# A change to a kernel

A Trainium2 kernel in raw Bass. Each change is traced through the code before it is run; then its result is given, and at the end why.

## The inputs

From the reference program:

~~~python
D_MODEL = 1024
BATCH = 1
SEQ = 512
DEPTH = 1
RET_HEADS = D_MODEL // 256
RET_QK_DIM = D_MODEL
RET_V_DIM = 2 * D_MODEL
RET_HEAD_QK = RET_QK_DIM // RET_HEADS
RET_HEAD_V = RET_V_DIM // RET_HEADS
RET_CHUNK = 128
ROPE_BASE = 10000.0
GN_EPS = 1e-5
CONV_DIM = D_MODEL
CONV_WIDTH = 31
LN_EPS = 1e-5
RMS_EPS = 1e-6
IN_SPLITS = (RET_QK_DIM, RET_QK_DIM, RET_V_DIM, RET_V_DIM, CONV_DIM, CONV_DIM, CONV_DIM, D_MODEL, D_MODEL)
IN_WIDTH = sum(IN_SPLITS)
MEM_LEN = 256
EPS = 1e-6
HEAD_DIM = 64
ATTN_WIDTH = D_MODEL // 2
ATTN_Q_HEADS = ATTN_WIDTH // HEAD_DIM
ATTN_KV_HEADS = 2
ATTN_REP = ATTN_Q_HEADS // ATTN_KV_HEADS
KV_WIDTH = ATTN_KV_HEADS * HEAD_DIM
WINDOW = 128
ATTN_BLOCK = 128
SGU_WIDTH = D_MODEL - ATTN_WIDTH
SGU_GROUP_DIM = 64
SGU_GROUPS = SGU_WIDTH // SGU_GROUP_DIM
SGU_CHUNK = 128
IN_WIDTH_2 = ATTN_WIDTH + 2 * KV_WIDTH + 2 * SGU_WIDTH
X_HEADS = 4
X_HEAD_DIM = D_MODEL // X_HEADS
N_GROUPS = 4
EXPERTS_PER_GROUP = 8
TOP_K = 2
MOE_BLOCK = 256
def setup_inputs(seed=0):
    out = dict(first_inputs(seed))
    for name, value in second_inputs(seed + 1).items():
        if name != "x":
            out[name + "_2"] = value
    return out
def setup_inputs(seed=0):
    import zlib
    import numpy as np
    out = dict(_drawn_inputs(seed))
    spreads = {}
    factors = {'conv_b': 4.25,
     'conv_ln_g': 4.19,
     'conv_ln_b': 8.0,
     'post_norm_g': 3.744,
     'q_norm_2': 2.953,
     'attn_sinks_2': 4.419,
     'sgu_norm_2': 4.14,
     'out_norm_sgu_2': 2.86,
     'norm_cross_2': 6.414,
     'norm_mem_2': 5.247,
     'cq_norm_2': 5.503,
     'ck_norm_2': 5.935,
     'norm_ffn_2': 8.0}
    for name, (base, spread) in spreads.items():
        noise = np.random.default_rng([zlib.crc32(name.encode()), seed]).standard_normal(out[name].shape)
        drawn = base * np.exp(spread * noise) if base else spread * noise
        out[name] = __import__('jax').numpy.asarray(drawn.astype(out[name].dtype))
    for name, factor in factors.items():
        out[name] = (out[name] * factor).astype(out[name].dtype)
    return out
~~~

## The kernel

This version passes the check below. Parts that the changes do not touch are left out, as marked.

~~~python
from contextlib import ExitStack
import concourse.bass as bass
import numpy as np
from concourse import mybir
P = 128
S = 512
D = 1024
MT = S // P
KT = D // P
HEADS, HQK, HV = 4, 256, 512
TAPS = 31
WIN_COLS = (1024, 1024, 2048, 2048, 1024, 1024, 1024, 1024, 1024)
# ... lines 13 to 17 left out
GROUPS, PER_GROUP = 4, 8
EXPERTS, FF = GROUPS * PER_GROUP, 512
SLOTS = 64
MAX_BLOCKS = EXPERTS + (2 * S - 1) // SLOTS + 1
# ... lines 22 to 24 left out
ARENA = 21740
# ... lines 26 to 33 left out
def const_table():
# ... lines 35 to 39 left out
    parts = [
        ("ident", np.eye(P)),
        ("before", (p[:, None] < p[None, :])),
# ... lines 43 to 56 left out
    at = 0
# ... lines 58 to 67 left out
class Stage:
    def __init__(self, base, uses):
        self.base = list(base)
        self.places = [k % len(base) for k in range(uses)] if isinstance(uses, int) else list(uses)
        self.per = [self.places.count(b) for b in range(len(base))]
    def place(self, k):
        return self.places[k]
    def before(self, k, i=0):
        b = self.places[k]
        return i * self.per[b] + (self.base[b] + self.places[:k].count(b))
def stages(n, plan):
    base, out = [0] * n, {}
    for name, uses, steps in plan:
        out[name] = st = Stage(base, uses)
        base = [b + steps * p for b, p in zip(base, st.per)]
    return out
class Chain:
# ... lines 85 to 92 left out
        self.at, self.per = self.base + self.count, per
        self.base, self.count = i * per + self.at, 0
    def leave(self, steps):
        assert self.count == self.per, (self.count, self.per)
        self.base, self.count = (self.at + self.per * steps, 0) if steps else (None, 0)
# ... lines 98 to 114 left out
BANK_PLAN = [
# ... lines 116 to 126 left out
    ("moe", 6, 1),
]
CHUNK_PLAN = [
# ... lines 130 to 132 left out
    ("xv", (1,), 1), ("xk", (0, 1), 1), ("out2", (0, 1), 1), ("xq", (0, 1), 1), ("xv_rest", (0,), 1), ("xout", (1, 0), 1), ("moe", 3, 1),
# ... lines 134 to 159 left out
ROWS = TAPS + 3 + 5 + 3
FFN_COL = TAPS + 7
LOGITS = 8 + EXPERTS
BLOCK2_COLS = 5
def build(nc, a, out):
    banks, chunks = stages(8, BANK_PLAN), stages(3, CHUNK_PLAN)
    ctx = ExitStack()
    with ctx:
        def sb(name, shape, dt=F32):
            return ctx.enter_context(nc.sbuf_tensor(name, shape, dt))
        def sem(name):
            return ctx.enter_context(nc.semaphore(name))
        ring = sb("ring", [P, 3, 4096])
# ... lines 173 to 181 left out
        def piece_parts(n):
            return parts[:, (n - 2) % 5] if (n - 2) % 5 < 4 else fifth_part
        small = sb("small", [P, 512])
        arena = sb("arena", [P, ARENA])
# ... lines 186 to 190 left out
        def carve(shape, at=None):
            n = int(np.prod(shape))
            lo = taken[0] if at is None else at
            assert lo + n <= ARENA, (lo, n)
            if at is None:
                taken[0] = lo + n
            v = arena[:, lo:lo + n]
            if len(shape) == 2:
                v = v.rearrange("p (a b) -> p a b", a=shape[0])
            if len(shape) == 3:
                v = v.rearrange("p (a b c) -> p a b c", a=shape[0], b=shape[1])
            return v
# ... lines 203 to 219 left out
        apad = carve([TAPS - 1 + S])
# ... lines 221 to 223 left out
        conv_sum, ln_rstd = carve([S], at=ARENA - S), carve([S], at=ARENA - 2 * S)
# ... lines 225 to 241 left out
        x = carve([MT, D], at=ARENA - MT * D)
# ... lines 243 to 261 left out
        sgu_w = ring[:, 2, 0:8 * P].rearrange("p (g n) -> p g n", g=8)
        sgu_wT = ring[:, 2, 8 * P:16 * P].rearrange("p (g n) -> p g n", g=8)
# ... lines 264 to 266 left out
        assert second_free + 4 * S <= ARENA - MT * D
        mem = carve([MM, D], at=0)
        memT = ring[:, 2, MM * D:MM * D + KT * MEM].rearrange("p (t n) -> p t n", t=KT)
        xv_tok = ring[:, 2, 0:MM * D].rearrange("p (m d) -> p m d", m=MM)
# ... lines 271 to 275 left out
        assert taken[0] <= ARENA - MT * D
# ... lines 277 to 284 left out
        assert taken[0] <= ARENA - MT * D
# ... lines 286 to 292 left out
        loc = carve([MT, 8])
        top_group, top = carve([MT, 8]), carve([MT, 8])
        counts_over = carve([EXPERTS, S // SLOTS - 1])
        place_e = carve([MT, EXPERTS])
        e_tmp = carve([2 * MT, EXPERTS])
        slot_oh = carve([2 * MT, SLOTS])
        block_is = carve([2 * MT, 64])
        block_oh = carve([2 * MT, 64])
        expert_free = taken[0]
        h3T = carve([KT, S], at=expert_free)
        xg = carve([D])
        t_h, hid = carve([FF]), carve([FF])
        y_blk = carve([D])
        taken[0] = expert_free + KT * S
        y_low = carve([D])
# ... lines 308 to 313 stand in the diff
        top_i = sb("top_i", [P, MT, 8], U32)
        dest_i = sb("dest_i", [P, 3, 2 * MT], I32)
        slot_tok = sb("slot_tok", [SLOTS, 64], U32)
        idx = sb("idx", [SLOTS, 1], U32)
        idx_out = sb("idx_out", [SLOTS, 1], U32)
        plan_row = sb("plan_row", [1, P], I32)
        n_steps = sb("n_steps", [1, 1], I32)
        conv_dram = nc.dram_tensor("conv_dram", [P, KT, S], F32).ap()
        gates_dram = nc.dram_tensor("gates_dram", [KT, P, 2, S], F32).ap()
        h3_rows = nc.dram_tensor("h3_rows", [S, D], F32).ap()
        ps = ctx.enter_context(nc.psum_tensor("ps", [P, 8, 512], F32))
        bank_filled = [sem(f"bank{b}_filled") for b in range(8)]
        bank_drained = [sem(f"bank{b}_drained") for b in range(8)]
        weights_landed = [sem(f"weights{s}_landed") for s in range(3)]
        weights_used = [sem(f"weights{s}_used") for s in range(3)]
        const_in, cols_in, x_in, c_in, pos_in, rows_in = (sem(n) for n in (
            "const_in", "cols_in", "x_in", "c_in", "pos_in", "rows_in"))
# ... lines 331 to 359 left out
        ffn_in, h3_stored, gate_in, gate_ready = (sem(n) for n in (
            "ffn_in", "h3_stored", "gate_in", "gate_ready"))
        h3T_even = sem("h3T_even_ready")
# ... lines 363 to 367 left out
        half_landed = [sem(f"expert_half{n}_landed") for n in range(6)]
        piece_hi = sem("piece_hi_ready")
# ... lines 370 to 374 left out
        pool_own, actT_hi, h3T_ready = sem("pool_own"), sem("actT_hi_ready"), sem("h3T_ready")
# ... lines 376 to 378 left out
        out_done = sem("out_done")
# ... lines 380 to 399 left out
        def row(v, n=None):
            return v.rearrange("(o n) -> o n", o=1)
# ... lines 402 to 407 left out
        def piece_released(eng, g):
            if g in PIECE_FILLS:
                stage, k = PIECE_FILLS[g]
                eng.wait_ge(bank_filled[banks[stage].place(k)], banks[stage].before(k) + 1)
            else:
                eng.wait_ge(piece_used[g % 4], PIECE_USES[g])
        block = ctx.enter_context(nc.Block())
        @block.sync
        def _(sp):
            def chunk(stage, j, halves, i=0):
                st = chunks[stage]
                s, n = st.place(j), st.before(j, i)
                if not (isinstance(n, int) and n == 0):
                    sp.wait_ge(weights_used[s], n)
                for dst, src in halves(ring[:, s, :]):
                    sp.dma_start(dst, src).then_inc(weights_landed[s], 16)
            def pair(r, src):
                k, n = src.shape[1], src.shape[2]
                v = r[:, 0:k * n].rearrange("p (k n) -> p k n", k=k)
                return [(v[:, 0:k // 2, :], src[:, 0:k // 2, :]), (v[:, k // 2:k, :], src[:, k // 2:k, :])]
# ... lines 428 to 466 left out
            def mix_chunk(j):
                src = (w_ret[:, 0:KT], w_ret[:, KT:], w_conv)[j // 2]
                stage, use = ("mix", j) if j < 3 else ("mix_rest", j - 3)
                chunk(stage, use, lambda r: pair(r, src[:, :, j % 2 * 512:(j % 2 + 1) * 512]))
# ... lines 471 to 498 left out
            for dst, v in ((qn_row, "q_norm_2"), (kn_row, "k_norm_2"), (sgun_row, "sgu_norm_2"), (sink_row, "attn_sinks_2")):
                sp.dma_start(dst, row(a[v]).partition_broadcast(P)).then_inc(gains_in, 16)
            sp.wait_ge(weights_used[2], chunks["moe"].before(2))
            sp.dma_start(sgu_w, a["sgu_w_2"].rearrange("g i j -> i g j")).then_inc(sguw_in, 16)
            project("xv", tiles(a["w_cv_2"])[:, :, 0:512])
            for stage, w in (("xk", "w_ck_2"), ("out2", "w_out_2")):
                project(stage, tiles(a[w]))
            sp.wait_ge(actT_ready, 7 * KT)
            for dst, v in ((cqn_row, "cq_norm_2"), (ckn_row, "ck_norm_2")):
                sp.dma_start(dst, row(a[v]).partition_broadcast(P)).then_inc(mem_in, 16)
            sp.dma_start(ffn_row, row(a["norm_ffn_2"]).partition_broadcast(P)).then_inc(ffn_in, 16)
            sp.dma_start(wr[:, :, 0:GROUPS], tiles(a["w_router_group_2"])).then_inc(ffn_in, 16)
            for g in range(GROUPS):
                lo = 8 + g * PER_GROUP
                sp.dma_start(wr[:, :, lo:lo + PER_GROUP], tiles(a["w_router_expert_2"][g])).then_inc(ffn_in, 16)
            project("xq", tiles(a["w_cq_2"]))
# ... lines 515 to 524 stand in the diff
                        else:
                            for c in range(2):
                                sp.wait_ge(piece_split[4 * j + 2 * n + c], before)
                    sp.dma_start(dst, half).then_inc(half_landed[2 * j + n], 16)
            for j in (0, 1, 2):
                if j == 2:
                    sp.wait_ge(actT_ready, 9 * KT)
                sp.wait_ge(weights_used[j], chunks["moe"].before(j))
                expert_weights(j, 0)
# ... lines 534 to 552 stand in the diff
        def _(pe):
            def landed(stage, j, i=0):
                st = chunks[stage]
                pe.wait_ge(weights_landed[st.place(j)], (st.before(j, i) + 1) * 32)
                return ring[:, st.place(j), :]
            def bank(stage, k, i=0):
                st = banks[stage]
                n = st.before(k, i)
                if not (isinstance(n, int) and n == 0):
                    pe.wait_ge(bank_drained[st.place(k)], n)
                return ps[:, st.place(k), :]
            def filled(stage, k, last):
                last.then_inc(bank_filled[banks[stage].place(k)], 1)
            def product(o, lhs, rhs):
                for k, (l, r) in enumerate(zip(lhs, rhs)):
# ... lines 568 to 577 left out
            def project(stage, srcT, mtiles, widths, rows_wait=None):
                k = 0
                for j, n in enumerate(widths):
                    r = landed(stage, j)
                    w = r[:, 0:KT * n].rearrange("p (k n) -> p k n", k=KT)
                    for m in range(mtiles):
# ... lines 584 to 586 left out
                        mm.then_inc(bank_filled[banks[stage].place(k)], 1)
# ... lines 588 to 600 left out
            def split_project(stage, widths, g, first_bank=0, ready=None, beside=None):
                k = first_bank
                for n in widths:
                    ks = 1024 // n
                    for q in range(KT // ks):
                        w = split(g).rearrange("p h (k n) -> p h k n", k=ks)
                        for m in range(MT):
                            o = bank(stage, k + m) if q == 0 else ps[:, banks[stage].place(k + m), :]
                            for c in range(ks):
                                t = q * ks + c
                                if ready is not None and k == first_bank and m == 0:
                                    pe.wait_ge(actT_ready, ready + t + 1)
                                mm = split_product(o[:, 0:n], hi_lo(actT[:, :, t, m * P:(m + 1) * P]),
                                                   hi_lo(w[:, :, c, :]), t == 0, t == KT - 1)
                            if q == KT // ks - 1:
                                filled(stage, k + m, mm)
                        piece_done(g, mm)
                        if beside is not None:
                            beside(q)
# ... lines 620 to 626 stand in the diff
                pe.transpose(o[:, t * nrow:(t + 1) * nrow], colrows[:, t * P:(t + 1) * P], ident[0:nrow, 0:nrow])
            filled("columns", 0, pe.transpose(o[:, KT * nrow:KT * nrow + 8], sgub_rows[:, :], ident[0:8, 0:8]))
            pe.wait_ge(h0_ready, MT)
            for t in range(KT):
                turn("hT", t, [h0[:, m, t * P:(t + 1) * P] for m in range(MT)])
            o = bank("mod", 0)
            for g in range(4):
                pe.wait_ge(ada_ready, g + 1)
                n = 2 if g < 3 else 1
                for c in range(4):
                    mm = product(o[:, 4 * g + c:4 * g + c + 1], [ada_sum[:, 2 * g + q, c * P:(c + 1) * P] for q in range(n)],
                                 [cst("ones")[:, 0:1]] * n)
            filled("mod", 0, mm)
            def conv_weights(n):
                return split(n).rearrange("p h (k n) -> p h k n", k=KT)
# ... lines 642 to 656 left out
            def four_tiles(outs, k0, g, ready=None):
                for q in range(4):
                    w = split(g + q).rearrange("p h (k n) -> p h k n", k=2)
                    for k in range(4):
                        o = ps[:, banks[outs].place(k0 + k), :] if q else bank(outs, k0 + k)
                        for c in range(2):
                            if ready is not None and k == 0:
# ... lines 664 to 730 left out
            def turn_rows(stage, src, n):
                pe.wait_ge(row_ready, n * MT)
                for t in range(KT):
                    turn(stage, t, [src[:, m, t * P:(t + 1) * P] for m in range(MT)])
# ... lines 735 to 808 left out
            for half, stage in enumerate(("xqT", "xqT_rest")):
                pe.wait_ge(xq_ready, 1 + half)
                for c in range(4):
                    t = 4 * half + c
                    turn(stage, c, [xq_tok[:, m, t * P:(t + 1) * P] for m in range(MT)])
                if half == 0:
# ... lines 815 to 837 left out
            def logits(t):
                pe.wait_ge(h3T_ready if t % 2 else h3T_even, t // 2 + 1)
                for m in range(MT):
                    o = ps[:, banks["route"].place(m), :] if t else bank("route", m)
# ... lines 842 to 852 left out
            product(o[:, 0:MT * EXPERTS], [cst("before"), cst("ones")],
# ... lines 854 to 862 left out
            pe.wait_ge(plan_col_ready, 1)
            filled("route", 5, pe.transpose(bank("route", 5)[0:1, 0:P], plan_col, ident))
            def turn_slots(stage, k, rows, n, i=0):
                o = bank(stage, k, i)
                pe.nop().then_inc(settled, 1)
                for q in range(n):
                    mm = pe.transpose(o[:, q * SLOTS:(q + 1) * SLOTS], rows[0:SLOTS, :].rearrange("s (p t) -> s t p", t=n)[:, q, :],
                                      ident[0:SLOTS, 0:SLOTS])
                filled(stage, k, mm)
            pe.wait_ge(plan_ready, 2)
            steps = pe.snap(pe.value_load(n_steps[0:1, 0:1], min_val=EXPERTS - 1, max_val=MAX_BLOCKS - 1))
            pe.wait_ge(xg_in, 16)
            turn_slots("moe0", 0, xg, KT)
            def up(stage, b, i=0):
                st = banks[stage]
# ... lines 878 to 885 stand in the diff
                    if n == 4:
                        o = bank(stage, 2, i)
                    pe.wait_ge(piece_split[n], b + 1)
                    w = piece_parts(n)
                    for c in range(2):
                        t = 2 * (n % 4) + c
                        half = slice(c * 512, (c + 1) * 512)
                        if n < 4:
                            mm = split_product(o[0:SLOTS, :], [xgT[:, t, h, :] for h in range(2)], [w[:, h, half] for h in range(2)],
                                               t == 0, t == KT - 1)
                        else:
                            rows = xgT[:, t].rearrange("p h s -> p (h s)")
                            pe.matmul(o, rows, w[:, 0, half], start=t == 0, stop=False)
                            mm = pe.matmul(o, rows, w[:, 1, half], start=False, stop=t == KT - 1)
                    if n % 4 == 3:
                        filled(stage, 1 + n // 4, mm)
                    else:
                        mm.then_inc(up_used, 1)
                pe.wait_ge(xg_in, (b + 2) * 16)
                turn_slots(stage, 0, xg, KT, i)
            def down(c):
                st = banks["moe"]
                ys = [bank("moe", 4 + g, c) for g in range(2)]
                pe.wait_ge(bank_drained[st.place(3)], st.before(3, c))
                for n in range(4):
                    pe.wait_ge(piece_split[8 + n], c + 1)
                    w = piece_parts(8 + n)
                    for g in range(2):
                        rows = hidT[:, n].rearrange("p h s -> p (h s)")
                        pe.matmul(ys[g], rows, w[:, 0, g * 512:(g + 1) * 512], start=n == 0, stop=False)
                        mm = pe.matmul(ys[g], rows, w[:, 1, g * 512:(g + 1) * 512], start=False, stop=n == 3)
                        if n == 3:
                            filled("moe", 4 + g, mm)
                    if n < 3:
                        mm.then_inc(down_used, 1)
            def turn_hidden(stage, b, i=0):
                pe.wait_ge(hid_ready, b + 1)
                turn_slots(stage, 3, hid, 4, i)
            up("moe_first", 0)
            pe.wait_ge(block_w_ready, 1)
# ... lines 926 to 935 stand in the diff
            own = Chain(act, act_own)
            def full(stage, k, i=0):
                st = banks[stage]
                act.wait_ge(bank_filled[st.place(k)], st.before(k, i) + 1)
                return ps[:, st.place(k), :]
            def drained(stage, k, ins):
                ins.then_inc(bank_drained[banks[stage].place(k)], 1)
            def release(stage, j):
                act.nop().then_inc(weights_used[chunks[stage].place(j)], 1)
            split_to = [0]
            def ahead(upto):
                for g in range(split_to[0], upto):
                    stage, j, k, _ = PIECE_CHUNK[g]
                    st = chunks[stage]
                    if k == 0:
                        act.wait_ge(weights_landed[st.place(j)], (st.before(j) + 1) * 32)
                    if g >= 4:
                        piece_released(act, g - 4)
                    act.copy(parts[:, g % 4, 0, :], ring[:, st.place(j), k * 1024:(k + 1) * 1024]).then_inc(dense_hi, 1)
                split_to[0] = max(upto, split_to[0])
            sets = [0]
            def roots(src, dst, eps_col, scale=1.0):
                sets[0] += 1
# ... lines 959 to 965 stand in the diff
                act.dma_start(colrows[at:at + v.shape[0], :], v).then_inc(cols_in, 16)
                at += v.shape[0]
            act.dma_start(colrows[at:at + 1, 0:512], row(a["out_norm_attn_2"])).then_inc(cols_in, 16)
            act.dma_start(colrows[at:at + 1, 512:], row(a["out_norm_sgu_2"])).then_inc(cols_in, 16)
            at += 1
            act.dma_start(colrows[at:at + 1, :], row(a["norm_ffn_2"])).then_inc(cols_in, 16)
            at += 1
            act.dma_start(colrows[at:at + 1, :], a["pre_norm_g"]).then_inc(cols_in, 16)
            for k in range(2):
                act.dma_start(colrows[at + 1 + k:at + 2 + k, :], a["b_ada"][:, k * D:(k + 1) * D]).then_inc(cols_in, 16)
            act.dma_start(sgub_rows[:, :], a["sgu_b_2"]).then_inc(cols_in, 16)
            act.wait_ge(x_in, 16)
            for m in range(MT):
                own(act.activation(h0[:, m, :], x0[:, m, :], ACT.Square, accum_out=st_ms[:, m:m + 1]))
                own.wait()
# ... lines 981 to 985 left out
            def take_T(stage, col):
                for t in range(KT):
                    o = full(stage, t)
                    kw = {} if col is None else {"scale": cols[:, t, col:col + 1]}
                    act.activation(actT[:, 0, t, :], o, ACT.Copy, **kw).then_inc(actT_hi, 1)
            def weigh(i, lo, hi):
# ... lines 992 to 995 left out
                for k in range(lo, hi):
                    j = TAPS - POOL_TAPS + k
                    act.activation(products[:, k, :], apad[:, j:j + S], ACT.Copy,
                                   scale=cols[:, i, j:j + 1]).then_inc(products_ready, 1)
            for t in range(KT):
                own(act.copy(x0T[:, t, :], full("hT", t)))
# ... lines 1002 to 1040 left out
            def high_T(srcs):
                for t, v in srcs:
                    act.copy(actT[:, 0, t, :], v).then_inc(actT_hi, 1)
# ... lines 1044 to 1050 left out
            def gated_conv():
# ... lines 1052 to 1055 left out
                for t in range(KT):
                    act.wait_ge(ln_y_ready, t + 1)
                    g, bias = cols[:, t, TAPS + 1:TAPS + 2], cols[:, t, TAPS + 2:TAPS + 3]
# ... lines 1059 to 1062 left out
            for h in range(HEADS):
                g = PIECE[f"head{h}"]
                ahead(g + 7)
                for m in range(MT):
                    own(act.copy(v_tok[:, m, :], full(f"hv{h}", m)))
# ... lines 1068 to 1089 left out
                for e in range(4):
                    own(act.copy(retT[:, h * 4 + e, :], full(f"ht{h}", e)))
# ... lines 1092 to 1097 left out
            for n in range(3):
# ... lines 1099 to 1101 left out
                for q in range(4):
                    ahead(g + 8 * n + 9 + q)
                    src = (retT[:, KT:, :], conv_backT, mergedT)[n]
                    if n == 2:
                        act.wait_ge(merged_ready, 2 * q + 2)
                    high_T([(t, src[:, t, :]) for t in (2 * q, 2 * q + 1)])
            def take(stage, k, dst, func=ACT.Copy, done=None, n=512, mtiles=None, scale=None):
# ... lines 1109 to 1111 left out
                own(act.activation(dst, o[:, 0:n], func, **({} if scale is None else {"scale": scale})))
                own.wait()
                drained(stage, k, act.nop())
                if done is not None:
                    act.nop().then_inc(done, 1)
# ... lines 1117 to 1120 left out
            def out_squares(k, dst):
                own(act.activation(squares[:, 0:512], full("out", k), ACT.Square, accum_out=dst))
# ... lines 1123 to 1143 left out
            take_T("h2T", TAPS + 3)
            x_squares(MT - 1)
            act.wait_ge(in2_r_ready, 1)
            def take_turned():
                for r in range(4):
                    take("qkT", r, qT[:, r, :], done=qkT_ready)
                take("qkT", 4, kT[:, P:], done=qkT_ready)
                for c in range(4):
                    o = full("memT", c).rearrange("p (q n) -> p q n", q=2)
                    for q in range(2):
                        own(act.activation(memT[:, 2 * c + q, :], o[:, q, :], ACT.Copy, scale=cols[:, 2 * c + q, TAPS + 5:TAPS + 6]))
# ... lines 1155 to 1159 left out
            for k in range(16):
# ... lines 1161 to 1165 left out
                dst, n = ((q_tok, 512), (kv_tok, 256), (u_tok, 512), (g_tok, 512))[j]
                take("in2", k, dst[:, m, :], ACT.Gelu_apprx_tanh if j >= 2 else ACT.Copy, done=in2_ready, n=n,
# ... lines 1168 to 1172 left out
            def memory(u):
                stage, j, m = MEMORY[u]
                half = 1 if stage == "xv_rest" else j
                dst = (xk_tok if stage == "xk" else xv_tok)[:, m, half * 512:(half + 1) * 512]
# ... lines 1177 to 1179 left out
                own(act.activation(dst, o, ACT.Copy, scale=mem_r[:, m:m + 1]))
# ... lines 1181 to 1185 left out
            for n in range(MT):
# ... lines 1187 to 1189 left out
                half = 16 * (n % 2)
                for hd in range(AH):
                    v = s_tok[n % 2][:, hd, :]
                    act.activation(v, v, ACT.Exp, bias=nmx[:, half + hd:half + hd + 1],
                                   accum_out=den[:, half + hd:half + hd + 1]).then_inc(p_ready, 1)
                sinkx = nmx[:, half + AH:half + 2 * AH]
# ... lines 1196 to 1203 left out
            take_T("mixT", TAPS + 6)
# ... lines 1205 to 1207 left out
            for c in range(4):
                take("xkT", c, xkT[:, 2 * c:2 * c + 2, :].rearrange("p q n -> p (q n)"), done=xkT_ready)
            take_T("hqT", TAPS + 4)
# ... lines 1211 to 1213 left out
            for k in range(8):
                if k % MT == 0:
                    ahead(PIECE["xq"] + 7 + k)
                take("xq", k, xq_tok[:, k % MT, (k // MT) * 512:(k // MT + 1) * 512], done=xq_in,
# ... lines 1218 to 1221 left out
            for half, stage in enumerate(("xqT", "xqT_rest")):
                for c in range(4):
                    take(stage, c, xqT[:, 4 * half + c, :], done=xqT_ready)
                if half == 0:
# ... lines 1226 to 1238 left out
            for k in range(8):
                take("xpT", k, xpT[:, k, :], done=xpT_ready)
# ... lines 1241 to 1245 left out
                own(act.activation(h3_tok[:, m, :], x[:, m, :], ACT.Square, accum_out=st_ms[:, m:m + 1]))
                own.wait()
                act.activation(st_rms[:, m:m + 1], st_ms[:, m:m + 1], ACT.Sqrt, bias=eps[:, 0:1], scale=1.0 / D).then_inc(rms_ready, 1)
            for m in range(MT - 1):
                row_root(m)
            for t in range(1, KT, 2):
                if t == 3:
                    row_root(MT - 1)
                own(act.activation(h3T[:, t, :], full("h3T", t), ACT.Copy, scale=cols[:, t, FFN_COL:FFN_COL + 1]))
                own.wait()
                drained("h3T", t, act.nop())
                act.nop().then_inc(h3T_ready, 1)
            def high(n, block, used=None, ends=None):
                act.wait_ge(half_landed[2 * (n // 4) + n % 4 // 2], (block + 1) * 16)
                if ends is not None:
# ... lines 1261 to 1267 stand in the diff
                high(n, 0)
            act.wait_ge(gate_in, 1)
            act.activation(gexp, gexp, ACT.Exp).then_inc(gate_ready, 1)
            act.wait_ge(gate_in, 2)
            act.activation(dl, dl, ACT.Exp).then_inc(gate_ready, 1)
            act.wait_ge(plan_ready, 2)
            steps = act.snap(act.value_load(n_steps[0:1, 0:1], min_val=EXPERTS - 1, max_val=MAX_BLOCKS - 1))
            def high_hidden(stage, i=0):
                o = full(stage, 3, i)
                act.copy(hidT[:, :, 0, :], o[:, 0:4 * SLOTS].rearrange("p (t n) -> p t n", t=4)).then_inc(hidT_hi, 1)
            def high_rows(stage, k, i=0):
                o = full(stage, k, i)
                act.copy(xg_rows, o[:, 0:KT // 2 * SLOTS].rearrange("p (t n) -> p t n", t=KT // 2)).then_inc(xg_rows_ready, 1)
                act.copy(xgT[:, :, 0, :], o.rearrange("p (t n) -> p t n", t=KT)).then_inc(xgT_hi, 1)
            def gate(stage, i=0):
                drained(stage, 1, act.activation(t_h[0:SLOTS, :], full(stage, 1, i)[0:SLOTS, :], ACT.Silu))
            def low_up(stage, i=0):
                act.copy(up_low[0:SLOTS, :], full(stage, 2, i)[SLOTS:2 * SLOTS, :]).then_inc(up_low_ready, 1)
            def low_rows(c):
                for g in range(2):
                    act.copy(y_low[0:SLOTS, g * 512:(g + 1) * 512],
                             full("moe", 4 + g, c)[SLOTS:2 * SLOTS, :]).then_inc(y_low_ready, 1)
# ... lines 1290 to 1295 left out
            def round(b, i):
                high(7, b, used=(up_used, b * 4 + 1))
                gate("moe", i)
# ... lines 1299 to 1301 left out
                low_up("moe", i)
                high_rows("moe", 0, i)
# ... lines 1304 to 1308 left out
            with act.Fori(0, act.snap(steps - 1)) as r:
                high(2, r + 2, ends=("moe", 2, r))
# ... lines 1311 to 1314 left out
                high_hidden("moe", r)
                round(r + 2, r + 1)
            low_rows(act.snap(steps - 1))
            high_hidden("moe", act.snap(steps - 1))
            for n in range(8, 12):
                high(n, steps)
            low_rows(steps)
        @block.vector
        def _(dve):
            own = Chain(dve, dve_own)
            def full(stage, k, i=0):
                st = banks[stage]
                dve.wait_ge(bank_filled[st.place(k)], st.before(k, i) + 1)
                return ps[:, st.place(k), :]
            def drained(stage, k, ins):
                ins.then_inc(bank_drained[banks[stage].place(k)], 1)
            def mean_squares(srcs, dst, junk, ready_n=None):
                for m, s in enumerate(srcs):
                    own(dve.tensor_tensor_reduce(out=junk, in0=s, in1=s, scale=1.0, scalar=0.0, op0=ALU.mult,
                                                 op1=ALU.add, accum_out=dst[:, m:m + 1]))
                    own.wait()
                dve.nop().then_inc(ms_ready, 1)
            def head_squares(src, groups, width, dst, junk):
                own(dve.tensor_tensor(junk, src, src, ALU.mult))
                own.wait()
                own(dve.tensor_reduce(dst, junk.rearrange("p (g d) -> p g d", d=width), AX.X, ALU.add))
# ... lines 1341 to 1347 left out
            def low_T(stage, n, col):
                for t in range(KT):
# ... lines 1350 to 1352 left out
                    if col is None:
# ... lines 1354 to 1376 left out
            for bits in (5, 13, None):
                part = float(np.float32(left)) if bits is None else float(np.floor(left * 2 ** bits) / 2 ** bits)
# ... lines 1379 to 1390 left out
            def weigh_rows(stage, j, dst):
                st = chunks[stage]
                s = st.place(j)
                dve.wait_ge(weights_landed[s], (st.before(j) + 1) * 32)
                w = ring[:, s, :].rearrange("p (k n) -> p k n", k=KT)
                for t in range(KT):
                    if t < 2:
                        own(dve.tensor_scalar(dst[:, t, :], w[:, t, :], c_col[:, t:t + 1], None, ALU.mult))
                    else:
                        own.wait(1)
                        own(dve.scalar_tensor_tensor(out=dst[:, t % 2, :], in0=w[:, t, :], scalar=c_col[:, t:t + 1],
                                                     in1=dst[:, t % 2, :], op0=ALU.mult, op1=ALU.add))
                own.wait()
                dve.nop().then_inc(weights_used[s], 1)
                if stage == "ada" and j == 3:
                    own(dve.tensor_tensor(dst[:, 0, :], dst[:, 0, :], dst[:, 1, :], ALU.add))
# ... lines 1407 to 1436 left out
            own(dve.memset(apad[:, 0:TAPS - 1], 0.0))
            own.wait()
            for i in range(KT):
# ... lines 1440 to 1444 left out
                own(dve.tensor_tensor(apad[:, TAPS - 1:], o, sig_u, ALU.mult))
# ... lines 1446 to 1449 left out
                taps = TAPS - POOL_TAPS
                for j in range(taps):
                    acc = ps[:, TAP_BANKS[j % 2], :]
                    if j == 0:
                        own(dve.tensor_scalar(acc, apad[:, 0:S], col[:, 0:1], col[:, TAPS:TAPS + 1], ALU.mult, ALU.add))
# ... lines 1455 to 1610 left out
            for k, m in enumerate(OUT_TILES):
                reciprocals(m, m + 1)
                for half, use in enumerate((m, MT + k)):
                    lo = half * 512
# ... lines 1615 to 1621 left out
            low_T("h2T", 6, TAPS + 3)
# ... lines 1623 to 1746 left out
            low_T("mixT", 7, TAPS + 6)
            own(dve.memset(wr[:, :, GROUPS:8], 0.0))
            def add_out(stage, tile_done=None):
                for k in range(8):
# ... lines 1751 to 1755 left out
                    if tile_done is not None and k >= MT:
# ... lines 1757 to 1773 left out
            low_T("hqT", 8, TAPS + 4)
# ... lines 1775 to 1779 left out
            for half in range(2):
                dve.wait_ge(xq_in, MT * (half + 1))
                lo = half * 2 * MT
                for m in range(MT):
                    for c in range(2):
                        v = xq_tok[:, m, (2 * half + c) * XD:(2 * half + c + 1) * XD]
# ... lines 1786 to 1792 left out
                for m in range(MT):
                    for c in range(2):
                        hd = 2 * half + c
# ... lines 1796 to 1821 left out
            for m in range(MT):
# ... lines 1823 to 1826 left out
                dve.nop().then_inc(h3T_even, 1)
# ... lines 1828 to 1920 left out
                own.wait()
                dve.nop().then_inc(slot_oh_ready, 1)
            own(dve.tensor_scalar(n_steps[:, :], incl[0:1, EXPERTS - 1:EXPERTS], 1.0, None, ALU.subtract))
            own(dve.tensor_scalar(e_tmp[:, 0, :], incl, cst("token")[:, 0:1], 0.0, ALU.is_le, ALU.add, accum_out=plan_col))
            own.wait()
            dve.nop().then_inc(plan_ready, 1)
            own(dve.tensor_scalar(plan_col, plan_col, cst("first_blocks"), float(EXPERTS - 1), ALU.add, ALU.min))
            own.wait()
            dve.nop().then_inc(plan_col_ready, 1)
            own(dve.tensor_scalar(slot_tok[:, :], full("route", 6)[0:SLOTS, 0:64], float(SKIPPED),
                                  cst("last_row")[0:SLOTS, :], ALU.add, ALU.min))
            own.wait()
            drained("route", 6, dve.nop())
            dve.nop().then_inc(slots_ready, 1)
            own(dve.tensor_copy(plan_row[:, :], full("route", 5)[0:1, 0:P]))
# ... lines 1936 to 1944 stand in the diff
            dve.wait_ge(gate_ready, 2)
            own(dve.tensor_reduce(gsum, gexp.rearrange("p (m g) -> p m g", g=GROUPS), AX.X, ALU.add))
            own(dve.tensor_scalar(tden, dl, 1.0, None, ALU.add))
            own.wait()
            own(dve.tensor_tensor(tden, tden, gsum, ALU.mult))
            own.wait()
            own(dve.reciprocal(w01[:, 0:MT], tden))
            own.wait()
            own(dve.tensor_tensor(w01[:, MT:], w01[:, 0:MT], dl, ALU.mult))
            own.wait()
            own(dve.tensor_tensor(block_w, block_is, spread(w01, 64), ALU.mult))
            own.wait()
            dve.nop().then_inc(block_w_ready, 1)
            steps = dve.snap(dve.value_load(n_steps[0:1, 0:1], min_val=EXPERTS - 1, max_val=MAX_BLOCKS - 1))
            moe = Chain(dve, dve_moe)
            def rest(stage, k, dst, i=0):
                o = full(stage, k, i).rearrange("p (t n) -> p t n", t=KT)
                drained(stage, k, dve.tensor_tensor(dst[:, :, 1, :], o, dst[:, :, 0, :].bitcast(F32), ALU.subtract))
# ... lines 1963 to 1966 left out
            def add_rows(c):
                dve.wait_ge(y_blk_free, c + 1)
                dve.wait_ge(y_low_ready, (c + 1) * 2)
                for g in range(2):
                    moe(dve.tensor_tensor(y_blk[0:SLOTS, g * 512:(g + 1) * 512], full("moe", 4 + g, c)[0:SLOTS, :],
                                          y_low[0:SLOTS, g * 512:(g + 1) * 512], ALU.add))
                moe.wait()
                for g in range(2):
                    drained("moe", 4 + g, dve.nop())
                dve.nop().then_inc(y_sum_ready, 1)
            def hidden(stage, b, i=0):
                dve.wait_ge(up_low_ready, b + 1)
                moe(dve.tensor_tensor(up_sum[0:SLOTS, :], full(stage, 2, i)[0:SLOTS, :], up_low[0:SLOTS, :], ALU.add))
                moe.wait()
                drained(stage, 2, dve.nop())
                st = banks[stage]
                dve.wait_ge(bank_drained[st.place(1)], st.before(1, i) + 1)
                w = slot_w[0:SLOTS, b:b + 1] if isinstance(b, int) else slot_w[0:SLOTS, bass.ds(b, 1)]
                moe(dve.scalar_tensor_tensor(out=hid[0:SLOTS, :], in0=up_sum[0:SLOTS, :], scalar=w,
                                             in1=t_h[0:SLOTS, :], op0=ALU.mult, op1=ALU.mult))
                moe.wait()
                dve.nop().then_inc(hid_ready, 1)
                dve.wait_ge(xgT_hi, b + 2)
                rest(stage, 0, xgT, i)
            dve.wait_ge(xgT_hi, 1)
            rest("moe0", 0, xgT)
            for n in (6, 7):
                low(n, n - 2)
            own(dve.tensor_copy(slot_w[0:SLOTS, :], full("route", 7)[0:SLOTS, 0:64]))
            own.wait()
# ... lines 1997 to 2005 stand in the diff
                moe.enter(r, 4)
                for n in (2, 3, 4, 5):
                    low(n, r * 10 + (14 + n))
                add_rows(r)
                low_hidden("moe", r + 1, r)
                for n in (6, 7, 8, 9, 10, 11):
                    low(n, r * 10 + (14 + n))
                hidden("moe", r + 2, r + 1)
            moe.base = steps * moe.per + (moe.at - moe.per)
            moe.count = 0
            low_hidden("moe", steps, dve.snap(steps - 1))
            add_rows(dve.snap(steps - 1))
            for n in (8, 9, 10, 11):
                low(n, steps * 10 + (n - 2))
            add_rows(steps)
        @block.gpsimd
        def _(pool):
            own = Chain(pool, pool_own)
            split_to = [0]
            def lows(upto):
                for g in range(split_to[0], upto):
# ... lines 2027 to 2029 left out
                    pool.tensor_tensor(parts[:, g % 4, 1, :], ring[:, st.place(j), k * 1024:(k + 1) * 1024],
                                       parts[:, g % 4, 0, :].bitcast(F32), ALU.subtract).then_inc(dense_split, 1)
                    if last:
                        pool.wait_ge(dense_split, g + 1)
                        pool.nop().then_inc(weights_used[st.place(j)], 1)
# ... lines 2035 to 2055 left out
            pool.wait_ge(h3_stored, 16)
            pool.wait_ge(plan_ready, 1)
            steps = pool.snap(pool.value_load(n_steps[0:1, 0:1], min_val=EXPERTS - 1, max_val=MAX_BLOCKS - 1))
# ... lines 2059 to 2075 left out
            def turned(stage, i=0):
                st = banks[stage]
                pool.wait_ge(bank_filled[st.place(0)], st.before(0, i))
# ... lines 2079 to 2081 left out
            turned("moe", 0)
            gather(2)
            pool.wait_ge(out_done, 16)
            pool.nop().then_inc(y_blk_free, 1)
            with pool.Fori(0, pool.snap(steps - 1)) as r:
                turned("moe", r + 1)
# ... lines 2088 to 2090 left out
            add_to_out(pool.snap(steps - 1))
            added(pool.snap(steps - 1))
            add_to_out(steps)
_INS = ["x", "c", "positions", "w_ada", "b_ada", "pre_norm_g", "w_in", "conv_w", "conv_b", "conv_ln_g", "conv_ln_b",
        "w_ret_out", "w_conv_out", "w_out", "post_norm_g", "mem_2", "norm_mix_2", "w_in_2", "q_norm_2", "k_norm_2",
# ... lines 2096 to 2110 left out
~~~

## The check

Each version is built for the chip and then run in the instruction-level simulator with its race detector on. The run must end, and the outputs must be finite and agree with the reference within bounds. A version can fail by a data race, a semaphore race, a deadlock, NaN or inf, wrong values, a read of memory that it has not written, or a refusal by the build. The simulator fills memory that was never written with NaN and refuses most reads of bytes that still belong to an earlier tile. The race detector takes semaphore waits and drains, with what follows from them, as order. Queue order serves between TensorE's matmuls and transposes, except in the row-tile case below; on another engine it does not order a compute instruction's write after an earlier compute instruction's read, whatever the distance. It also counts as data races, when nothing orders them, two engines on one PSUM bank and 32-partition quadrant, reads included; two matmuls from different row tiles of one tiling mode into one bank and quadrant; and two Pool instructions in which different Q7 cores both read or both write the same 16 partitions, the cores being counted from each operand's start partition. A wait on an engine's compute instruction covers its earlier compute instructions. Most reads of SBUF or PSUM bytes last written under another tensor's name are refused, padding included.

## Change 1, to the kernel above

~~~diff
--- before.py
+++ after.py
@@ -308,6 +308,7 @@
         up_low, up_sum = carve([FF]), carve([FF])
         xg_rows = carve([KT // 2, SLOTS])
         block_w = block_oh
+        second_w = [carve([4096], at=ARENA - MT * D), carve([4096], at=0)]
         slot_w = carve([64])
         assert taken[0] <= MT * D + 10 * D + 2 * XD + D
         assert taken[0] <= ARENA - MT * D
@@ -515,10 +516,11 @@
             project("xv_rest", tiles(a["w_cv_2"])[:, :, 512:])
             project("xout", tiles(a["w_co_2"]))
             experts_w = [a[n].rearrange("e (p t) f -> e p (t f)", p=P) for n in ("w1_2", "w3_2", "w2_2")]
-            def expert_weights(j, expert, before=None):
+            def expert_weights(j, expert, before=None, place=None):
+                place = ring[:, j, :] if place is None else place
                 src = experts_w[j][bass.ds(expert, 1)].rearrange("o p n -> p (o n)")
                 for n in range(2):
-                    dst, half = ring[:, j, n * 2048:(n + 1) * 2048], src[:, n * 2048:(n + 1) * 2048]
+                    dst, half = place[:, n * 2048:(n + 1) * 2048], src[:, n * 2048:(n + 1) * 2048]
                     if before is not None:
                         if j == n == 0:
                             sp.wait_ge(w1_half_used, before)
@@ -534,19 +536,27 @@
             sp.wait_ge(row_ready, 3 * MT)
             sp.dma_start(h3_rows.rearrange("(m p) d -> p m d", p=P), h3_tok).then_inc(h3_stored, 16)
             sp.dma_start(out_v, x).then_inc(out_done, 16)
-            for j in range(2):
-                expert_weights(j, 1, 1)
+            sp.wait_ge(h3T_ready, KT // 2)
+            sp.wait_ge(h3T_even, KT // 2)
+            sp.wait_ge(h3_stored, 16)
+            expert_weights(1, 1, place=second_w[1])
+            sp.wait_ge(out_done, 16)
+            expert_weights(0, 1, place=second_w[0])
             sp.wait_ge(plan_ready, 2)
             steps = sp.snap(sp.value_load(n_steps[0:1, 0:1], min_val=EXPERTS - 1, max_val=MAX_BLOCKS - 1))
             def planned(b):
                 return sp.snap(sp.value_load(plan_row[0:1, bass.ds(b, 1)], min_val=0, max_val=EXPERTS - 1))
-            with sp.Fori(0, sp.snap(steps - 1)) as r:
-                e, e_before = planned(r + 2), planned(r + 1)
+            for n in range(4):
+                sp.wait_ge(half_landed[n], 32)
+            for j in range(2):
+                expert_weights(j, planned(2), 1)
+            expert_weights(2, planned(1), 1)
+            with sp.Fori(0, sp.snap(steps - 2)) as r:
+                e, e_before = planned(r + 3), planned(r + 2)
                 for j in range(2):
-                    expert_weights(j, e, r + 2)
-                expert_weights(2, e_before, r + 1)
+                    expert_weights(j, e, r + 3)
+                expert_weights(2, e_before, r + 2)
             expert_weights(2, planned(steps), steps)
-            sp.wait_ge(out_done, 16)
             sp.wait_ge(y_added, steps * 16 + 16)
             sp.nop().then_inc(settled, 1)
         @block.tensor
@@ -620,7 +630,7 @@
                         g += 1
                     k += MT
             pe.wait_ge(const_in, 16)
-            pe.wait_ge(cols_in, 16 * 14)
+            pe.wait_ge(cols_in, 16 * 15)
             nrow = ROWS
             o = bank("columns", 0)
             for t in range(KT):
@@ -878,8 +888,9 @@
                 o = bank(stage, 1, i)
                 pe.wait_ge(half_landed[0], (b + 1) * 16)
                 pe.wait_ge(xg_rows_ready, b + 1)
+                w1 = second_w[0] if isinstance(b, int) and b == 1 else ring[:, 0, :]
                 for t in range(KT // 2):
-                    mm = pe.matmul(o[0:SLOTS, :], xg_rows[:, t, :], ring[:, 0, t * FF:(t + 1) * FF], start=t == 0, stop=False)
+                    mm = pe.matmul(o[0:SLOTS, :], xg_rows[:, t, :], w1[:, t * FF:(t + 1) * FF], start=t == 0, stop=False)
                 mm.then_inc(w1_half_used, 1)
                 pe.wait_ge(bank_drained[st.place(0)], st.before(0, i))
                 for n in range(2, 8):
@@ -926,10 +937,13 @@
             filled("route", 7, product(bank("route", 7)[0:SLOTS, 0:64], [slot_oh[:, q, :] for q in range(2 * MT)],
                                        [block_w[:, q, :] for q in range(2 * MT)]))
             turn_hidden("moe_first", 0)
-            with pe.Fori(0, steps) as r:
-                up("moe", r + 1, r)
-                down(r)
-                turn_hidden("moe", r + 1, r)
+            up("moe", 1, 0)
+            down(0)
+            turn_hidden("moe", 1, 0)
+            with pe.Fori(0, pe.snap(steps - 1)) as r:
+                up("moe", r + 2, r + 1)
+                down(r + 1)
+                turn_hidden("moe", r + 2, r + 1)
             down(steps)
         @block.scalar
         def _(act):
@@ -959,7 +973,7 @@
                 act.wait_ge(ms_ready, sets[0])
                 act.activation(dst, src, ACT.Sqrt, bias=eps[:, eps_col:eps_col + 1], scale=scale).then_inc(rms_ready, 1)
             act.dma_start(pos_i[:, :], a["positions"].partition_broadcast(P)).then_inc(pos_in, 16)
-            per_feature = [a["conv_w"][0], a["conv_b"], a["conv_ln_g"], a["conv_ln_b"], row(a["norm_mix_2"]),
+            per_feature = [a["conv_w"][0][0:TAPS - 1], a["conv_w"][0][TAPS - 1:TAPS], a["conv_b"], a["conv_ln_g"], a["conv_ln_b"], row(a["norm_mix_2"]),
                            row(a["norm_cross_2"]), row(a["norm_mem_2"])]
             at = 0
             for v in per_feature:
@@ -1261,7 +1275,8 @@
                     full(*ends)
                 elif used is not None:
                     act.wait_ge(*used)
-                act.copy(piece_parts(n)[:, 0, :], ring[:, n // 4, n % 4 * 1024:(n % 4 + 1) * 1024]).then_inc(piece_hi, 1)
+                src = second_w[n // 4] if isinstance(block, int) and block == 1 and n < 8 else ring[:, n // 4, :]
+                act.copy(piece_parts(n)[:, 0, :], src[:, n % 4 * 1024:(n % 4 + 1) * 1024]).then_inc(piece_hi, 1)
             for g in range(len(PIECE_CHUNK) - 4, len(PIECE_CHUNK)):
                 piece_released(act, g)
             for n in range(2, 6):
@@ -1936,9 +1951,10 @@
             own.wait()
             drained("route", 5, dve.nop())
             dve.nop().then_inc(plan_ready, 1)
-            def low(n, done):
+            def low(n, done, src=None):
+                src = ring[:, n // 4, :] if src is None else src
                 dve.wait_ge(piece_hi, done + 1)
-                dve.tensor_tensor(piece_parts(n)[:, 1, :], ring[:, n // 4, n % 4 * 1024:(n % 4 + 1) * 1024],
+                dve.tensor_tensor(piece_parts(n)[:, 1, :], src[:, n % 4 * 1024:(n % 4 + 1) * 1024],
                                   piece_parts(n)[:, 0, :].bitcast(F32), ALU.subtract).then_inc(piece_split[n], 1)
             for n in (2, 3, 4, 5):
                 low(n, n - 2)
@@ -1997,9 +2013,11 @@
             drained("route", 7, dve.nop())
             hidden("moe_first", 0)
             for n in (2, 3, 4, 5):
-                low(n, 4 + n)
+                low(n, 4 + n, second_w[n // 4])
             low_hidden("moe_first", 0)
-            for n in (6, 7, 8, 9, 10, 11):
+            for n in (6, 7):
+                low(n, 4 + n, second_w[n // 4])
+            for n in (8, 9, 10, 11):
                 low(n, 4 + n)
             hidden("moe", 1)
             with dve.Fori(0, dve.snap(steps - 1)) as r:
~~~

### Trace

1. Hunks in order.
- `second_w`: two `[P, 4096]` arena views. `[0]` covers columns 17644 to 21740 (`ARENA - MT * D` = 21740 - 4096) and `[1]` covers 0 to 4096.
- `expert_weights` gains `place`, which defaults to `ring[:, j, :]`.
- SP tail: block 1's w3 and w1 go to `second_w` after waits on `h3T_ready`, `h3T_even`, `h3_stored` and `out_done`. Then come `half_landed[n] >= 32` for n = 0..3, block 2 into the ring, and a loop of `steps - 2` trips.
- PE: `cols_in` goes from 14 to 15 times 16; `up` picks `w1`; trip 0 of the MoE loop is peeled.
- ACT: `conv_w` is loaded by two DMAs; `high` picks its source.
- DVE: `low` gains `src`, used for pieces 2..7 of block 1.

2. Bounds and shapes. 17644 + 4096 = 21740 meets `assert lo + n <= ARENA` exactly. Both carves pass `at`, so `taken[0]` does not grow. Each view is 4096 fp32 columns, the same as a ring slot, so `place[:, n * 2048:(n + 1) * 2048]` fits, and `w1[:, t * FF:(t + 1) * FF]` with t up to 3 ends at 2048. All consumers are PE, ACT and DVE reading SBUF fp32, as they did from the ring.

3. The `cols_in` count. `per_feature` now has 8 entries. Two halves of the out norm, `norm_ffn_2`, `pre_norm_g`, two `b_ada` rows and `sgub_rows` add 7, giving 15 DMAs and 240 = `16 * 15`. The conv rows are 30 + 1 = 31, so `at` advances as before and `ROWS` is unchanged. Any other wait on `cols_in` is in unprinted lines.

4. Does `second_w[0]` overwrite `x` too soon? It is exactly `x = carve([MT, D], at=ARENA - MT * D)`. Readers shown include ACT's Square, which precedes the last `h3T_ready` increment on ACT, and `sp.dma_start(out_v, x)`. SP waits for `h3T_ready >= 4` and `out_done >= 16` before the w1 load. The DVE's use of `x` to form rows is followed by `row_ready`, waited at `3 * MT`. The printed readers are covered.

5. Does `second_w[1]` overwrite live data at 0..4096? `h3_tok`'s carve is not printed, and neither is the start of the MoE scratch. The assertion with `MT * D + 10 * D + ...` fits 4096 columns of rows at the bottom. If `h3_tok` is there, its store is closed by `sp.wait_ge(h3_stored, 16)`. The PE's eight h3T transposes are closed by `h3T_ready >= 4` and `h3T_even >= 4`, since each follows an evacuation of one filled bank. No printed line puts another live tile there.

6. The SP loop indices. Before it, block 2's w1 and w3 and block 1's w2 go to the ring with `before` = 1. Ring slots 0 and 1 were last used by block 0, so one use is the right count: `w1_half_used >= 1` and `piece_split[n] >= 1`. Trip 0 loads block 3 after 3 uses, and block 2's w2 after 2. A middle trip r = 10 loads block 13 after 13 uses. The last trip r = `steps - 3` loads block `steps` and w2 of `steps - 1`. The final line loads w2 of `steps`. With `steps` at least 31 the trip count is positive, and every block is loaded once.

7. The consumers' indices. The PE's peeled trip has b = 1 as a Python int, so `w1 = second_w[0]`; in the loop b = r + 2 and i = r + 1, giving blocks 2..`steps`. DVE pieces 2..7 after `hidden("moe_first", 0)` read `second_w[n // 4]`: pieces 2 and 3 from index 0, 4..7 from index 1. ACT's `high` takes `second_w` when `block == 1 and n < 8`. Its unprinted calls for block 1 must pass a plain 1; that cannot be read here. Within the loop `high(2, r + 2)` and `round(r + 2, r + 1)` use the ring, which agrees.

8. Could the new SP waits deadlock? `half_landed[n] >= 32` needs two loads per half. The first comes from `expert_weights(j, 0)` and the second from the calls just above. Neither second load waits for the plan, so 32 is reached. `h3T_ready` and `h3T_even` need nothing from SP that is issued later. No cycle is visible.

9. Now the semaphore of those second loads. The body ends in `sp.dma_start(dst, half).then_inc(half_landed[2 * j + n], 16)`. Block 0's loads and block 1's share `half_landed[0..3]`. The old call was `expert_weights(j, 1, 1)`. With `before` = 1 it waited for `w1_half_used >= 1` on the first half and for `piece_split[...] >= 1` on the rest. Each of those follows a consumer that had already passed its wait for 16. The new calls pass no `before`, so those waits are gone. What else orders block 1's increments after the consumers' waits for 16?

10. The SP waits between the two sets are `row_ready`, `h3T_ready`, `h3T_even`, `h3_stored` and `out_done`. On ACT, the increments of `h3T_ready` occur in the h3T loop, before `for n in range(2, 6)` calls `high(n, 0)` with `act.wait_ge(half_landed[...], 16)`. So reaching `h3T_ready >= 4` says nothing of those waits. `h3T_even` and `row_ready` come from the DVE before its `low` calls. On PE, `half_landed[0] >= 16` is inside `up`, after routing. The two DMA semaphores count only their own transfers, and the Trainium skill's DMA page says completion is not FIFO per issuing engine.

11. Take `half_landed[2]`. Suppose block 0's w3 half is still in flight with 16 increments due when block 1's half is issued with 16 more. ACT's wait for 16 before reading `ring[:, 1, 0:1024]` could then be met by a mixture, for instance 10 from the first and 6 from the second. The DMA page gives such a case: two DMAs in flight on one semaphore can pass the wait before the first has fully landed. The same would hold for `half_landed[3]`, and for `[0]` and `[1]` after `out_done`. In practice block 0 was issued earlier and probably landed long before, so values would come out right, but SP has no wait on `half_landed` itself between the two sets.

12. Does the added `sp.wait_ge(half_landed[n], 32)` help? It stands after the block 1 loads, so it separates block 2 from block 1 only. It does nothing for the pair 0 and 1. The waits for 32 on block 1 are sound, because block 2 is issued only after 32.

13. Weighing. Capacity, index arithmetic, the column load and the printed readers of the overlaid bytes hold. The likely fault is the unordered reuse of `half_landed[0..3]` between blocks 0 and 1, present on every schedule as a missing order. A data race on the ring slot would be a consequence of the same ambiguous wait. The remaining doubt is whether an unprinted wait orders block 0's landing. The forecast is a semaphore race.

Verdict before the run: it fails with a semaphore race (chance of passing: 24 in 100).

### Result

The version passed the check.

## Why change 1 passed

A near version deadlocked:

~~~text
DeadlockException: Deadlock detected!
simulate(): machine quiescent with 9 timeline(s) still parked — deadlock:
  The program has branches, so an instruction said to be still to come may never run.
  Core 0: SP is stuck at I-299 (EventSemaphore, just before kernel.py:530): h3T_ready (Sem247) is 4 and must be >= 8. Everything found on this core that adds to it has run; ACT I-7968 (EventSemaphore, just before kernel.py:1278) is the last in program order.
[cut]
~~~

From that version to this one:

~~~diff
--- before.py
+++ after.py
@@ -537,5 +537,6 @@
             sp.dma_start(h3_rows.rearrange("(m p) d -> p m d", p=P), h3_tok).then_inc(h3_stored, 16)
             sp.dma_start(out_v, x).then_inc(out_done, 16)
-            sp.wait_ge(h3T_ready, KT)
+            sp.wait_ge(h3T_ready, KT // 2)
+            sp.wait_ge(h3T_even, KT // 2)
             sp.wait_ge(h3_stored, 16)
             expert_weights(1, 1, place=second_w[1])
~~~

The riskiest place is the early reuse of arena bytes. `second_w[1]` takes columns 0 to 4096 and `second_w[0]` takes 17644 to 21740, the bytes of `x`. Two waits must mean that the eight h3T turns are finished: `sp.wait_ge(h3T_ready, KT // 2)` and `sp.wait_ge(h3T_even, KT // 2)`.

ACT runs `for t in range(1, KT, 2)`, which is four increments of `h3T_ready`. The even tiles are counted on `h3T_even`, as `h3T_ready if t % 2 else h3T_even` in `logits` shows. The near version waited for `KT` = 8 on the odd count alone. Its message says `h3T_ready (Sem247) is 4 and must be >= 8`, with ACT I-7968 the last that adds to it. SP therefore stopped at I-299, before block 1's loads. The rule is in the code: a wait cannot exceed the increments that its semaphore gets.

`sp.wait_ge(h3_stored, 16)` and `sp.wait_ge(out_done, 16)` close the two DMA reads of the old bytes. `h3_tok`'s place is not printed; that it lies in columns 0 to 4096 is likely.

Blocks 0 and 1 share `half_landed[0..3]`, and SP waits for none of these between the two sets of loads. The checker reported nothing there. Why it accepts this is not shown.

The trace in hindsight. Step 13 went wrong as a forecast of the checker. It calls the reuse of `half_landed[0..3]` "present on every schedule as a missing order" and takes that for a reported semaphore race. Nothing in the printed rules says how the detector treats the increments of two DMAs issued in order by one engine; that was assumed, and step 11 itself expected block 0 to have landed long before.

The mixture in step 11 is the DMA page's own warning about two DMAs in flight on one semaphore.

Steps 5 and 8 reached the place that mattered. Step 8 closed it with "No cycle is visible" and did not recount there; the four odd trips of `range(1, KT, 2)` against `KT // 2` = 4 would have settled it. Step 4 says the DVE's use of `x` is followed by `row_ready`; no printed line shows that increment.

To carry over. When a load is moved ahead onto reused bytes behind counts split between engines, recount each semaphore's increments from its own loop. Check that a hazard that the DMA page describes fits the code before forecasting that the detector will report it.
